# Transformer layer: two gated feed-forward blocks around low-rank attention and retention

A Trainium2 kernel in Tile, and a series of changes to it. Each change is traced through the code, then its result is given.

`gate_up` forms the gate and up projections as a 2×2 block product with seven products (`p1` to `p7`) for each of `NF` = 22 column blocks, every operand split into two F32R parts and multiplied by three TensorE matmuls. Sync DMAs bring weights into three `raw` slots, GpSimd forms their sums in four `s` slots, and `convert` splits them into eight `gu` slots. Intermediate results live in regions of `self.h` that `take` hands out in turn. For each pair of blocks `store` and `hidden_sums` write seven planes of `self.hid`, while `fetch_down` and `down_sums` prepare `self.wdt`, and `down` later loads both. Tile derives its waits from the accesses in code order, and `manual_schedule` keeps the engines it holds in code order.

## The inputs

The reference program's inputs, by name, type and shape:

~~~text
x: float32 [1, 1024, 1024]
positions: int32 [1, 1024]
ffn1_norm: float32 [1, 1024]
ffn1_w_gate: float32 [1, 1024, 2816]
ffn1_w_up: float32 [1, 1024, 2816]
ffn1_w_down: float32 [1, 2816, 1024]
mix_norm: float32 [1, 1024]
w_in: float32 [1, 1024, 2464]
q_norm: float32 [1, 256]
w_uq: float32 [1, 256, 768]
kv_norm: float32 [1, 128]
w_ukv: float32 [1, 128, 1024]
ret_decay_fwd: float32 [1, 8]
ret_decay_bwd: float32 [1, 8]
w_o: float32 [1, 1024, 1024]
ffn2_norm: float32 [1, 1024]
ffn2_w_gate: float32 [1, 1024, 2816]
ffn2_w_up: float32 [1, 1024, 2816]
ffn2_w_down: float32 [1, 2816, 1024]
final_norm: float32 [1024]
~~~

## The kernel

This version passes the check below. Parts that the changes do not touch are left out, as marked.

~~~python
import math
from contextlib import ExitStack
import numpy as np
import concourse.bass as bass
import concourse.tile as tile
from concourse import mybir
from concourse.bass_utils import run_bass_kernel_spmd
from concourse.masks import make_identity
from concourse._compat import with_exitstack
F32 = mybir.dt.float32
F32R = mybir.dt.float32r
BF16 = mybir.dt.bfloat16
I32 = mybir.dt.int32
AF = mybir.ActivationFunctionType
ALU = mybir.AluOpType
AX = mybir.AxisListType
PSUM = bass.MemoryType.PSUM
P = 128
S = 1024
NT = S // P
D = 1024
ND = D // P
DFF = 2816
NF = DFF // P
HA, HR, HD = 8, 8, 64
QL, KVL, RD = 256, 128, 32
QH = HD + RD
NC0 = QL + KVL + RD
C = 256
NCK = S // C
EPS = 1e-6
SCALE = QH ** -0.5
THETA = 10000.0
NROPE = 32
def _pieces(x, n, bits=8):
    out = []
    for _ in range(n - 1):
        m, e = math.frexp(x)
        c = math.ldexp(math.floor(m * 2 ** bits), e - bits)
        out.append(c)
        x -= c
    out.append(float(np.float32(x)))
    return out
def gap(pool, kb):
    pool.tile([P, kb * 256], F32, name="gap")
def fill_up(pool, size):
    pool.tile([P, size // 4], F32, name="fill", bufs=1)
class Layer:
    def __init__(self, ctx, tc):
        self.tc, self.nc, self.ctx, self.tctx = tc, tc.nc, ctx, ExitStack()
# ... lines 51 to 62 left out
    def rsqrt(self, pool, ss, mult, k, tag, later=False):
        v = self.nc.vector
        a = pool.tile([P, 4, k], F32, name=tag)
# ... lines 66 to 74 left out
        for _ in range(3):
# ... lines 76 to 78 left out
            else:
                ops.append(lambda: v.tensor_tensor(out=t, in0=y, in1=y, op=ALU.mult))
                ops.append(lambda: v.tensor_tensor(out=t, in0=t, in1=w, op=ALU.mult))
            ops.append(lambda: v.scalar_tensor_tensor(out=y, in0=t, scalar=1.5, in1=y,
                                                      op0=ALU.add, op1=ALU.mult))
        if later:
# ... lines 85 to 88 left out
    def mm3(self, out, l, r, start, stop):
        mm = self.nc.tensor.matmul
        mm(out, l[0], r[0], start=start, stop=False)
        mm(out, l[0], r[1], start=False, stop=False)
        mm(out, l[1], r[0], start=False, stop=stop)
    def row_squares(self, pool, t, junk):
        nc = self.nc
        s2 = pool.tile([P, 2], F32, name="s2")
# ... lines 97 to 100 left out
        ss = pool.tile([P, 1], F32, name="ss")
        nc.vector.tensor_tensor(out=ss, in0=s2[:, 0:1], in1=s2[:, 1:2], op=ALU.add)
        return ss
    def norm_parts(self, gbc, alloc, x, early):
        nc, v = self.nc, self.nc.vector
        xns, rs, chains = {}, {}, {}
        def some(k):
            for c in sorted(chains):
                for f in chains[c][:k]:
                    f()
                del chains[c][:k]
        def stats(c, later=False):
            if early:
                junk = [self.ps.tile([P, S], F32, name="mm") for _ in range(2)]
            else:
                xns[c] = alloc()
                junk = [xns[c][:, i] for i in range(2)]
            ss = self.small.tile([P, 2], F32, name="ss2", bufs=4)
            for i in range(2):
                nc.scalar.activation(out=junk[i], in_=self.h[:, 2 * c + i, :], func=AF.Square,
                                     accum_out=ss[:, i:i + 1])
            rs[c], chains[c] = self.rsqrt(self.small, ss, 1.0 / D, 2, "rs2", later=True)
            if not later:
                some(99)
        def scale(c, half):
# ... lines 126 to 130 left out
            for i in range(2):
                h, r = self.h[:, 2 * c + i, hs], rs[c][:, i:i + 1]
                if half:
                    nc.gpsimd.tensor_tensor(out=xn[:, i, hs], in0=h, in1=gbc[:, hs], op=ALU.mult)
                    v.tensor_scalar(out=xn[:, i, hs], in0=xn[:, i, hs], scalar1=r, scalar2=None,
                                    op0=ALU.mult)
                else:
                    v.scalar_tensor_tensor(out=xn[:, i, hs], in0=h, scalar=r, in1=gbc[:, hs],
                                           op0=ALU.mult, op1=ALU.mult)
                some(1)
        def turn(c, q):
            ps = self.ps.tile([P, 2, 2, P], F32, name="tp")
            for j in range(2):
                dt = 2 * q + j
                for i in range(2):
                    nc.tensor.transpose(ps[:, j, i], xns[c][:, i, dt * P:(dt + 1) * P],
                                        self.ident)
            dst = x[q][:, :, :, 2 * c * P:2 * (c + 1) * P]
            self.split(ps.rearrange("p j i n -> p j (i n)"), dst[:, :, 0], dst[:, :, 1])
            some(3)
        return stats, scale, turn
    def gain_rows(self, pool, gain):
        gbc = pool.tile([P, D], F32, name="gbc", bufs=1)
        self.nc.sync.dma_start(out=gbc, in_=gain.partition_broadcast(P))
        return gbc
    def x_tiles(self, pool):
        return [pool.tile([P, 2, 2, S], F32R, name=f"x{i}") for i in range(ND // 2)]
    @staticmethod
    def x_part(x, dt, cs):
        t = x[dt // 2]
        return t[:, dt % 2, 0, cs], t[:, dt % 2, 1, cs]
    def start(self, x):
        nc, tc = self.nc, self.tc
        keep = self.ctx.enter_context(tc.tile_pool(name="keep", bufs=1))
        fill_up(keep, 480)
        self.small = self.ctx.enter_context(tc.tile_pool(name="small", bufs=2))
        self.ps = self.ctx.enter_context(tc.tile_pool(name="ps", bufs=2, space=PSUM))
        fill_up(self.ctx.enter_context(tc.tile_pool(name="edge", bufs=1, side="right")), 480)
        self.h = self.ctx.enter_context(tc.tile_pool(name="h", bufs=1)).tile([P, NT, D], F32,
                                                                             name="h")
        self.xv = x[0].rearrange("(t p) d -> t p d", p=P)
        dram = self.ctx.enter_context(tc.tile_pool(name="dram", bufs=1,
                                                   space=bass.MemoryType.DRAM))
        self.hid = dram.tile([NF // 2, 7, P, 512], F32, name="hid")
        self.wdt = dram.tile([NF // 2, 4, P, 512], F32, name="wdt")
        self.hres = dram.tile([NT, P, D], F32, name="hres")
        self.load_x(0, 1)
        warm = self.small.tile([P, 1], F32, name="warm", bufs=1)
        nc.vector.memset(warm, 0.0)
        nc.scalar.activation(out=warm, in_=warm, func=AF.Silu)
        self.ident = keep.tile([P, P], F32, name="ident")
        make_identity(nc, self.ident)
    def load_x(self, a, b):
        for t in range(a, b):
            self.nc.sync.dma_start(out=self.h[:, t, :], in_=self.xv[t])
    def ffn(self, gain, wg, wu, wd, first, extra=None):
        nc, tc = self.nc, self.tc
        with ExitStack() as ctx:
            self.gate_up(ctx, gain, wg, wu, wd, first)
        if first:
            self.tabs = self.tctx.enter_context(tc.tile_pool(name="tabs", bufs=1))
            fill_up(self.tabs, 32)
        with ExitStack() as ctx:
            self.down(ctx, wd, first, extra)
    def gate_up(self, ctx, gain, wg, wu, wd, first):
        nc, tc, v = self.nc, self.tc, self.nc.vector
        HF = S // 2
        def open_pool(name, bufs=1, side="left"):
            return ctx.enter_context(tc.tile_pool(name=name, bufs=bufs, side=side,
                                                  reuse_waits="tile"))
        epool = open_pool("early")
        early = epool.tile([P, 4, 512], F32, name="early")
        spool = open_pool("sum", 4, "right")
        wpool = open_pool("gu", 8, "right")
        rpool = open_pool("raw", 3, "right")
        raws, sums, wts, X = {}, {}, {}, {}
        def fetch(n, f):
            raw = raws[n, f] = rpool.tile([P, D], F32, name="raw")
            w = {"g": wg, "u": wu}[n][0]
            nc.sync.dma_start(out=raw.rearrange("p (t n) -> p t n", n=P),
                              in_=w[:, f * P:(f + 1) * P].rearrange("(t p) n -> p t n", p=P))
        h1, h2 = slice(0, 512), slice(512, 1024)
        def combine(f):
            g, u = raws["g", f], raws["u", f]
            s = {k: spool.tile([P, 512], F32, name="s") for k in (1, 3, 2, 4)}
            tt = nc.gpsimd.tensor_tensor
            tt(out=s[1], in0=u[:, h1], in1=u[:, h2], op=ALU.add)
            tt(out=s[2], in0=s[1], in1=g[:, h1], op=ALU.subtract)
            tt(out=s[3], in0=g[:, h1], in1=u[:, h1], op=ALU.subtract)
            tt(out=s[4], in0=g[:, h2], in1=s[2], op=ALU.subtract)
            sums[f] = s
        def convert(f, k):
            src = (raws["g", f][:, h1] if k == "a11" else raws["g", f][:, h2] if k == "a12" else
                   raws["u", f][:, h2] if k == "a22" else sums[f][k])
            w = wpool.tile([P, 2, 512], F32R, name="gu")
            self.split(src, w[:, 0], w[:, 1])
            wts[f, k] = w
        def product(out, f, a, b, start):
            w, x = wts.pop((f, a)), X[b]
            for dt in range(4):
                l, r = w[:, :, dt * P:(dt + 1) * P], x[:, :, dt]
                for i, (p, q) in enumerate(((0, 0), (0, 1), (1, 0))):
                    nc.tensor.matmul(out, l[:, p], r[:, q], start=start and dt == 0 and i == 0,
                                     stop=dt == 3 and i == 2, skip_group_check=True)
        all_ = slice(0, D)
        room = {"u2": ((4, h1), (6, h1)), "u3": ((5, h1), (7, h1)), "up": ((0, all_), (1, all_)),
                "gate1": ((2, h1), (2, h2)), "gate2": ((3, h1), (3, h2)),
                "p1": ((4, h2), (5, h2)), "s": ((6, h2), (7, h2))}
        turns = {}
        def take(name):
            i = turns[name] = turns.get(name, -1) + 1
            row, cols = room[name][i % 2]
            return self.h[:, row, cols]
        banks, kept = {}, {}
        def p1(f):
            banks[f] = [self.ps.tile([P, HF], F32, name="dn")]
            product(banks[f][0], f, "a11", "11", True)
            kept[f, "p1"] = (early[:, 2 * f] if f < 2 else
                             take("p1"))
            nc.scalar.copy(out=kept[f, "p1"], in_=banks[f][0])
        def p2(f):
            product(banks[f][0], f, "a12", "21", False)
            kept[f, "gate1"] = (early[:, 2 * f + 1] if f < 2 else
                                take("gate1"))
            nc.scalar.activation(out=kept[f, "gate1"], in_=banks[f][0], func=AF.Silu)
        def add(out, ps, other):
            v.tensor_tensor(out=out, in0=ps, in1=other, op=ALU.add)
        def p6(f):
            b = self.ps.tile([P, HF], F32, name="tp")
            product(b, f, 2, "t2", True)
            kept[f, "u2"] = take("u2")
            add(kept[f, "u2"], b, kept[f, "p1"])
        def p7(f):
            mm = self.ps.tile([P, S], F32, name="mm")
            banks[f] += [mm[:, h1], mm[:, h2]]
            product(banks[f][1], f, 3, "t3", True)
            kept[f, "u3"] = take("u3")
            add(kept[f, "u3"], banks[f][1], kept[f, "u2"])
        def p5(f):
            product(banks[f][2], f, 1, "t1", True)
            kept[f, "up"] = take("up")
            add(kept[f, "up"][:, h2], banks[f][2], kept[f, "u3"])
        def p4(f):
            product(banks[f][1], f, "a22", "t4", False)
            up = kept[f, "up"]
            add(up[:, h1], banks[f][1], kept[f, "u2"])
            v.tensor_tensor(out=up[:, h1], in0=up[:, h1], in1=kept[f, "gate1"], op=ALU.mult)
        def p3(f):
            product(banks[f][2], f, 4, "22", False)
            up, g = kept[f, "up"], take("gate2")
            add(g, banks[f][2], kept[f, "u2"])
            nc.scalar.activation(out=g, in_=g, func=AF.Silu)
            kept[f, "hidden"] = up
            return [lambda: v.tensor_tensor(out=up[:, h2], in0=up[:, h2], in1=g, op=ALU.mult)]
        def store(f):
            up, m = kept[f, "hidden"], f // 2
            nc.sync.dma_start(out=self.hid[m, f % 2], in_=up[:, h1])
            if f % 2:
                nc.sync.dma_start(out=self.hid[m, 2], in_=up[:, h2])
        def hidden_sums(m):
            e, o = kept.pop((2 * m, "hidden")), kept.pop((2 * m + 1, "hidden"))
            s1, s2 = take("s"), take("s")
            tt = nc.gpsimd.tensor_tensor
            tt(out=s1, in0=e[:, h2], in1=o[:, h2], op=ALU.add)
            tt(out=s2, in0=s1, in1=e[:, h1], op=ALU.subtract)
            tt(out=e[:, h2], in0=e[:, h1], in1=e[:, h2], op=ALU.subtract)
            tt(out=e[:, h1], in0=o[:, h1], in1=s2, op=ALU.subtract)
            return [lambda i=i, s=s: nc.sync.dma_start(out=self.hid[m, i], in_=s)
                    for i, s in ((3, s1), (4, s2), (5, e[:, h2]), (6, e[:, h1]))]
        def fetch_down(m):
            b = kept["down"] = epool.tile([P, 4, 512], F32, name="early")
            for i in range(2):
                nc.sync.dma_start(out=b[:, 2 * i:2 * i + 2].rearrange("p k n -> p (k n)"),
                                  in_=wd[0][(2 * m + i) * P:(2 * m + i + 1) * P])
        def down_sums(m):
            b = kept.pop("down")
            tt = nc.gpsimd.tensor_tensor
            tt(out=b[:, 0], in0=b[:, 1], in1=b[:, 0], op=ALU.subtract)
            tt(out=b[:, 1], in0=b[:, 3], in1=b[:, 1], op=ALU.subtract)
            tt(out=b[:, 3], in0=b[:, 3], in1=b[:, 0], op=ALU.subtract)
            tt(out=b[:, 2], in0=b[:, 2], in1=b[:, 3], op=ALU.subtract)
            return [lambda i=i, j=j: nc.sync.dma_start(out=self.wdt[m, i], in_=b[:, j])
                    for i, j in ((0, 0), (1, 3), (2, 1), (3, 2))]
        pools = {}
        def x_block(k):
            pools[k] = tc.tile_pool(name=f"x{k}", bufs=1, reuse_waits="tile")
            pool = pools[k].__enter__()
            ctx.push(pools[k])
            X[k] = pool.tile([P, 2, 4, HF], F32R, name=f"x{k}")
        for k in ("11", "21", "t2", "t3", "t1", "t4"):
            x_block(k)
        with tc.tile_pool(name="gbc", bufs=2, reuse_waits="tile") as gpool:
            if first:
                self.load_x(1, 4)
            gbc = self.gain_rows(gpool, gain[0])
            fetch("g", 0)
            fetch("u", 0)
            if first:
                self.load_x(4, NT)
            else:
                for t in range(NT):
                    nc.sync.dma_start(out=self.hres[t], in_=self.h[:, t])
            fetch("g", 1)
            rs = {}
            def stats(t0, n):
                ss = gpool.tile([P, n], F32, name=f"ssn{n}", bufs=2)
                for i in range(n):
                    junk = self.ps.tile([P, S], F32, name="mm")
                    nc.scalar.activation(out=junk, in_=self.h[:, t0 + i, :], func=AF.Square,
                                         accum_out=ss[:, i:i + 1])
                r = self.rsqrt(gpool, ss, 1.0 / D, n, f"rsn{n}")
                for i in range(n):
                    rs[t0 + i] = r[:, i:i + 1]
            def scale(t):
                h, r = self.h[:, t], rs[t]
                v.scalar_tensor_tensor(out=h, in0=h, scalar=r, in1=gbc, op0=ALU.mult, op1=ALU.mult)
            def turn(k, t, src):
                ps = self.ps.tile([P, 4, P], F32, name="tp")
                for j in range(4):
                    nc.tensor.transpose(ps[:, j], src[:, j * P:(j + 1) * P], self.ident)
                dst = X[k][:, :, :, t * P:(t + 1) * P]
                self.split(ps, dst[:, 0], dst[:, 1])
            convert(0, "a11")
            convert(0, "a12")
            for c in range(2):
                stats(2 * c, 2)
                for t in (2 * c, 2 * c + 1):
                    scale(t)
                    turn("11", t, self.h[:, t, h1])
            for t in range(4):
                turn("21", t, self.h[:, t, h2])
            p1(0)
            combine(0)
            stats(4, 4)
            p2(0)
            convert(1, "a11")
            convert(1, "a12")
            tt = lambda eng, o, a, b: eng.tensor_tensor(out=o, in0=a, in1=b, op=ALU.subtract)
            t2s = {}
            for t in range(4):
                lo, hi = self.h[:, t], self.h[:, t + 4]
                scale(t + 4)
                t2s[t] = gpool.tile([P, 512], F32, name="t2", bufs=4)
                tt(v, lo[:, h1], hi[:, h1], lo[:, h1])
                tt(v, t2s[t], hi[:, h2], lo[:, h1])
                turn("t2", t, t2s[t])
                tt(nc.gpsimd, hi[:, h1], hi[:, h2], hi[:, h1])
                tt(nc.gpsimd, lo[:, h2], lo[:, h2], t2s[t])
            p1(1)
            for k in (2, 3):
                convert(0, k)
            for t in range(4):
                turn("t3", t, self.h[:, t + 4, h1])
            p2(1)
            p6(0)
            for t in range(4):
                turn("t1", t, self.h[:, t, h1])
            p7(0)
            for k in (1, "a22"):
                convert(0, k)
            fetch("u", 1)
            for t in range(4):
                turn("t4", t, self.h[:, t, h2])
            p5(0)
            convert(0, 4)
            combine(1)
        x_block("22")
        for t in range(4):
            turn("22", t, self.h[:, t + 4, h2])
        p4(0)
        p3(0)[0]()
        fetch("g", 2)
        store(0)
        convert(1, 2)
        fetch("u", 2)
        convert(1, 3)
        p6(1)
        p7(1)
        convert(1, 1)
        convert(1, "a22")
        p5(1)
        convert(1, 4)
        p4(1)
        combine(2)
        p3(1)[0]()
        steps = [(g, f, k) for f in range(2, NF) for g, k in (
            (p1, "a11"), (p6, 2), (p7, 3), (p2, "a12"), (p5, 1), (p4, "a22"), (p3, 4))]
        with tc.manual_schedule():
            late, stores = [], []
            for n in (0, 1):
                convert(*steps[n][1:])
            for n, (g, f, k) in enumerate(steps):
                if g is p1:
                    if f + 1 < NF:
                        fetch("g", f + 1)
                if n + 2 < len(steps):
                    convert(*steps[n + 2][1:])
                for c in late:
                    c()
                if g is p1:
                    store(f - 1)
                late = g(f) or []
                if g is p6:
                    if f + 1 < NF:
                        fetch("u", f + 1)
                    if f == 2:
                        fetch_down(0)
                    stores = hidden_sums(f // 2 - 1) if f % 2 == 0 else []
                    if f % 2 and f > 3:
                        stores = down_sums(f // 2)
                elif g is p2:
                    for c in stores:
                        c()
                    if f % 2 == 0 and f > 2:
                        fetch_down(f // 2)
                elif g is p7:
                    if f + 1 < NF:
                        combine(f + 1)
                elif g is p4 and f in (2, 3):
                    for c in down_sums(f - 2):
                        c()
                    if f == 2:
                        fetch_down(1)
        for c in late:
            c()
        store(NF - 1)
        for c in hidden_sums(NF // 2 - 1):
            c()
    def down(self, ctx, wd, first, extra):
# ... lines 460 to 462 left out
        upool = ctx.enter_context(tc.tile_pool(name="u", bufs=1))
        rpool = ctx.enter_context(tc.tile_pool(name="rawd", bufs=3, reuse_waits="tile"))
        wpool = ctx.enter_context(tc.tile_pool(name="wd", bufs=NF // 2 + 1 if tail else 3,
                                               reuse_waits="tile"))
        res = self.xv if first else self.hres
        HF, NM = 512, NF // 2
        u1, u2, u3 = (upool.tile([P, 4, HF], F32, name=f"u{i}") for i in range(3))
        def quadrant(i, j, t):
            return self.h[:, 4 * i + t, j * HF:(j + 1) * HF]
        def operands(m, a, b):
            raw = rpool.tile([P, 2, HF], F32, name="rawd")
            nc.sync.dma_start(out=raw[:, 0], in_=self.hid[m, a])
            if isinstance(b, int):
                src = self.wdt[m, b - 1]
            else:
                r, c = 2 * m + b[0], b[1] * HF
                src = wd[0][r * P:(r + 1) * P, c:c + HF]
            nc.sync.dma_start(out=raw[:, 1], in_=src)
            w = wpool.tile([P, 2, 2, HF], F32R, name="wd")
            self.split(raw.rearrange("p k n -> p (k n)"), w[:, 0].rearrange("p k n -> p (k n)"),
                       w[:, 1].rearrange("p k n -> p (k n)"))
            return w
        def mm(out, w, t, start, stop):
            ts_ = slice(t * P, (t + 1) * P)
            for i, (p, q) in enumerate(((0, 0), (0, 1), (1, 0))):
                nc.tensor.matmul(out, w[:, p, 0, ts_], w[:, q, 1], start=start and i == 0,
                                 stop=stop and i == 2, skip_group_check=True)
        def half_add(out, ps, other):
            v.scalar_tensor_tensor(out=out, in0=ps, scalar=0.5, in1=other, op0=ALU.mult,
                                   op1=ALU.add)
        def add(i, j, t, u):
            q = quadrant(i, j, t)
            nc.gpsimd.tensor_tensor(out=q, in0=q, in1=u[:, t], op=ALU.add)
        def to_quadrant(i, j):
            return lambda t, ps: half_add(quadrant(i, j, t), ps, quadrant(i, j, t))
        def after1(t, ps):
            nc.scalar.activation(out=u1[:, t], in_=ps, func=AF.Copy, scale=0.5)
        def after6(t, ps):
            half_add(u2[:, t], ps, u1[:, t])
            add(0, 1, t, u2)
            add(1, 0, t, u2)
        def after7(t, ps):
            half_add(u3[:, t], ps, u2[:, t])
            add(1, 1, t, u3)
        banks = {}
        passes = ((0, False, 0, (0, 0), after1), (1, False, 4, 2, after6),
# ... lines 509 to 511 left out
        for n, (side, on, a, b, after) in enumerate(passes):
            if not on and side == 0:
                banks[0] = [self.ps.tile([P, HF], F32, name=("dn", "tp")[t % 2]) for t in range(4)]
            elif not on:
                ms = [self.ps.tile([P, S], F32, name="mm") for _ in range(2)]
                banks[1] = [ms[t // 2][:, t % 2 * HF:(t % 2 + 1) * HF] for t in range(4)]
            if tail and n == len(passes) - 1:
                ws = [operands(m, a, b) for m in range(NM)]
                for t in range(4):
# ... lines 521 to 524 left out
            for m in range(NM):
                w = operands(m, a, b)
                for t in range(4):
                    mm(banks[side][t], w, t, not on and m == 0, m == NM - 1)
                if n == 0 and m == 2:
                    for t in range(NT):
                        nc.sync.dma_start(out=self.h[:, t], in_=res[t])
                if n == 1 and m == 2 and extra:
                    with tc.tile_pool(name="tab", bufs=1) as pool:
                        extra(pool.tile([P, 2 * D], F32, name="tab"))
            for t in range(4):
                after(t, banks[side][t])
    def tables(self, buf, positions, dec_f, dec_b):
        nc, v = self.nc, self.nc.vector
        n, H2, at = NROPE, 2 * HR, 0
        def scratch(*shape):
            nonlocal at
            size = math.prod(shape)
            t = buf[:, at:at + size]
            at += size
            return t if len(shape) == 1 else t.rearrange("p (a b) -> p a b", a=shape[0])
        d, a, z, z2 = (scratch(H2) for _ in range(4))
        nc.sync.dma_start(out=d[:, 0:HR], in_=dec_f[0].partition_broadcast(P))
        nc.sync.dma_start(out=d[:, HR:H2], in_=dec_b[0].partition_broadcast(P))
        v.scalar_tensor_tensor(out=a, in0=d, scalar=-1.0, in1=d, op0=ALU.mult, op1=ALU.max)
        nc.scalar.activation(out=z, in_=a, func=AF.Exp, scale=-1.0)
# ... lines 551 to 559 left out
        lg = self.lg = self.tabs.tile([P, H2], F32, name="lg")
        v.scalar_tensor_tensor(out=lg, in0=a, scalar=-2.0, in1=d, op0=ALU.mult, op1=ALU.add)
        pairs = lg.rearrange("p (s g a) -> p s g a", s=2, a=2)
        self.cdec = self.tabs.tile([P, 2, HR // 2], F32, name="cdec")
# ... lines 564 to 568 left out
        lgr = self.lgr = self.tabs.tile([P, HR], F32, name="lgr")
        v.tensor_copy(out=lgr[f_], in_=lg[f_, 0:HR])
        v.tensor_copy(out=lgr[b_], in_=lg[b_, HR:H2])
        i_, dist = scratch(1), scratch(4)
        nc.gpsimd.iota(i_, pattern=[[0, 1]], base=0, channel_multiplier=1,
                       allow_small_or_imprecise_dtypes=True)
        tab = self.kdec = self.tabs.tile([P, 2, H2], F32, name="kdec")
# ... lines 576 to 588 left out
        at += 1
        nc.sync.dma_start(out=pi_.bitcast(I32), in_=positions[0].rearrange("(t p) -> p t", p=P))
        v.tensor_copy(out=pf, in_=pi_.bitcast(I32))
        for f in range(n):
            nc.gpsimd.memset(inv[:, f:f + 1], float(np.float32(THETA ** (-f / n))))
        nc.gpsimd.memset(hp, math.pi / 2)
        self.cos = self.tabs.tile([P, NT, n], F32, name="cos")
        self.sin = self.tabs.tile([P, NT, n], F32, name="sin")
# ... lines 597 to 614 left out
    def masks(self):
        nc, v, lg = self.nc, self.nc.vector, self.lg
        W = C + P
# ... lines 618 to 631 left out
    def rope(self, pool, src, dst, cos, sin, nh, half):
        nc, v = self.nc, self.nc.vector
        a = pool.tile([P, nh, 2, half], F32, name="ropeA")
        b = pool.tile([P, nh, 2, half], F32, name="ropeB")
# ... lines 636 to 642 left out
    def mix(self, mix_norm, w_in, q_norm, w_uq, kv_norm, w_ukv, w_o):
        nc, tc = self.nc, self.tc
        rctx, kctx, xctx, cctx, mctx = (ExitStack() for _ in range(5))
        def open_pool(name, bufs=1, side="right"):
            return tc.tile_pool(name=name, bufs=bufs, side=side)
        with open_pool("edge2") as edge, open_pool("rg") as rg_pool:
            fill_up(edge, 32)
            self.rg = rg_pool.tile([P, NT, HR * HD], F32, name="rg")
            c_pool = cctx.enter_context(open_pool("c", side="left"))
            self.c = c_pool.tile([P, NT, NC0], F32, name="c")
# ... lines 653 to 663 left out
            with open_pool("qn") as qn_pool, open_pool("rawo", 4) as raws:
                self.qn = qn_pool.tile([P, NT, HA, QH], F32, name="qn")
# ... lines 666 to 679 left out
    def project(self, mix_norm, w_in, q_norm, kv_norm, rctx, kctx, xctx):
        nc, tc = self.nc, self.tc
        w = w_in[0].rearrange("(t p) n -> p t n", p=P)
        CW = 256
        wctx = ExitStack()
        xpool = xctx.enter_context(tc.tile_pool(name="x", bufs=1, side="right"))
        x = self.x_tiles(xpool)
        with (tc.tile_pool(name="gap", bufs=1) as pg, tc.tile_pool(name="w0", bufs=2) as p0,
              tc.tile_pool(name="xn", bufs=2, side="right") as pn):
            gap(pg, 23)
            w0 = p0.tile([P, 2, ND, NC0], F32R, name="w0", bufs=1)
            for dt in range(0, ND, 2):
                raw = p0.tile([P, 2, NC0], F32, name="raw0")
# ... lines 693 to 695 left out
            stats, scale, turn = self.norm_parts(
                gbc, lambda: pn.tile([P, 2, D], F32, name="xn"), x, False)
            order = (2, 3, 0, 1)
            def products(t):
                ts_ = slice(t * P, (t + 1) * P)
                o = self.ps.tile([P, 512], F32, name="dn")
                for dt in range(ND):
                    self.mm3(o[:, 0:NC0], self.x_part(x, dt, ts_),
                             (w0[:, 0, dt], w0[:, 1, dt]), dt == 0, dt == ND - 1)
                nc.scalar.copy(out=self.c[:, t], in_=o[:, 0:NC0])
# ... lines 706 to 716 left out
        wpool = wctx.enter_context(tc.tile_pool(name="win", bufs=2, side="right"))
        tiles = {}
        def load(ch, dt):
            raw = wpool.tile([P, 2, CW], F32, name="rawin")
            c0 = NC0 + ch * CW
            nc.sync.dma_start(out=raw, in_=w[:, dt:dt + 2, c0:c0 + CW])
            wts = []
            for i in range(2):
                wts.append(wpool.tile([P, 2, CW], F32R, name="win", bufs=5))
                self.split(raw[:, i], wts[i][:, 0], wts[i][:, 1])
            return wts
        nh = CW // HD
        for ch in range(8):
            if ch % 2 == 0:
                ms = [self.ps.tile([P, S], F32, name="mm") for _ in range(2)]
                os_ = [ms[t // 4][:, (t % 4) * CW:(t % 4 + 1) * CW] for t in range(NT)]
            else:
                ms = [self.ps.tile([P, 512], F32, name=("dn", "tp")[i % 2]) for i in range(4)]
# ... lines 735 to 750 left out
            if ch == 0:
                self.rq, self.rk, self.mask, self.rv = (
                    ctx.enter_context(tc.tile_pool(name=nm, bufs=1)).tile([P, HR, k], F32, name=nm)
# ... lines 754 to 760 left out
            for t in range(NT):
# ... lines 762 to 766 left out
                elif kind == 2:
                    vv = self.rv[:, t, cs].rearrange("p (h d) -> p h d", h=nh)
                    nc.scalar.copy(out=self.rv[:, t, cs], in_=os_[t])
                    mu = self.small.tile([P, nh], F32, name="mu")
# ... lines 771 to 779 left out
    def retention(self, xpool):
# ... lines 781 to 784 left out
        def carve(name, dtype, *names):
            buf = xpool.tile([P, 4 * S], dtype, name=name, bufs=1)
            at = 0
            for nm in names:
                nm, size = nm if isinstance(nm, tuple) else (nm, S)
                places.setdefault(nm, []).append(buf[:, at:at + size])
                at += size
        def take(nm, *shape):
            i = turns[nm] = turns.get(nm, -1) + 1
            t = places[nm][i % len(places[nm])]
            names = " ".join("abc"[:len(shape)])
            return t.rearrange(f"p ({names}) -> p {names}", **dict(zip("abc", shape)))
        def queries(half):
            qz.append([take("qz", 2, 512) for _ in range(2)])
            for a in range(2):
                nc.gpsimd.memset(qz[half][a][(1 - a) * HD:(2 - a) * HD].bitcast(F32), 0.0)
        def transposes(src, hp, half, ps=None):
            cs = slice(hp * P, (hp + 1) * P)
            if ps is None:
                ps = self.ps.tile([P, 512], F32, name="tp")
# ... lines 805 to 820 left out
        def fill(eng, k=1):
            q = queues[eng]
            for _, f in q[:k]:
                f()
            del q[:k]
        def need(eng, key):
            q = queues[eng]
            last = max((i for i, (x, _) in enumerate(q) if x == key), default=-1)
            fill(eng, last + 1)
        def whole(h):
            return h % 2 == 1
# ... lines 832 to 836 left out
            def hi():
                nc.scalar.copy(out=vhl[:, :, 0], in_=self.rv[:, :, hc])
                queues["pool"].append((("v", h), lambda: nc.gpsimd.tensor_tensor(
                    out=vhl[:, :, 1], in0=self.rv[:, :, hc], in1=vhl[:, :, 0].bitcast(F32),
                    op=ALU.subtract)))
# ... lines 842 to 845 left out
        def decayed(h):
            hc = slice(h * HD, (h + 1) * HD)
            vd = vds[h] = take("vd", NT, 2, HD)
            for s_ in range(2):
                for r in range(R2):
                    queues["act"].append((("vd", h), lambda s_=s_, r=r: nc.scalar.activation(
                        out=vd[:, r::R2, s_], in_=self.rv[:, r::R2, hc], func=AF.Copy,
                        scale=self.kdec[:, r, s_ * HR + h:s_ * HR + h + 1])))
        def states(hp, ps=None):
            if ps is None:
                ps = self.ps.tile([P, 512], F32, name="tp")
# ... lines 857 to 886 left out
        def scores(h, half, c):
            k, q = kTs[h // 2, half], qz[half][h % 2]
            if c == 0:
                ps = self.ps.tile([P, S], F32, name="mm")
# ... lines 891 to 897 left out
        def masked(h, half, c):
# ... lines 899 to 901 left out
            sf = take("sw", R2, C) if whole(h) else pool.tile([P, R2, C], F32, name="sf", bufs=2)
# ... lines 903 to 910 left out
        def cross(h, half):
            q = qz[half][h % 2]
            u = us[h, half] = self.ps.tile([P, 512], F32, name="dn")
# ... lines 914 to 920 left out
        def decay(h, half):
            need("act", ("qdec", h))
            u3 = us[h, half].rearrange("p (c i) -> p c i", c=2)
            v.tensor_tensor(out=u3, in0=u3, in1=vs[h][1].unsqueeze(1).broadcast_to([P, 2, C]),
                            op=ALU.mult)
# ... lines 926 to 942 left out
        def output(h, half):
            ot = units[h, half] = pool.tile([P, 512], F32, name="ot")
            nc.scalar.copy(out=ot, in_=us.pop((h, half)))
        def place(src, hp, half):
            return src[:, half * 4:half * 4 + 4, hp * P:(hp + 1) * P]
        def back(h, half):
            ot = units.pop((h, half))
            ps = self.ps.tile([P, 512], F32, name="tp")
            for j in range(4):
                nc.tensor.transpose(ps[:, j * P:(j + 1) * P], ot[:, j * P:(j + 1) * P], self.ident)
            def reduce():
                v.tensor_reduce(out=self.rq[:, half * 4:half * 4 + 4, h * HD:(h + 1) * HD],
                                in_=ps.rearrange("p (j s e) -> p j e s", j=4, s=2), axis=AX.X,
                                op=ALU.add)
            return reduce
        def square(hp, half):
            sq = sums[hp, half] = pool.tile([P, 4, P], F32, name="sq", bufs=1)
            queues["act"].append((("sq", hp, half), lambda: nc.scalar.activation(
                out=sq, in_=place(self.rq, hp, half), func=AF.Square)))
        def total(hp, half):
            need("act", ("sq", hp, half))
            if half == 0:
                sums[hp] = self.small.tile([P, 2, 4, 2], F32, name="ss16")
# ... lines 966 to 987 left out
        def unit(i):
            return seq[i] if 0 <= i < n else None
# ... lines 990 to 994 left out
        ps = self.ps.tile([P, S], F32, name="mm")
# ... lines 996 to 1002 left out
        states(0, self.ps.tile([P, S], F32, name="mm")[:, 0:512])()
# ... lines 1004 to 1006 left out
        places["shl"].append(pool.tile([P, S], F32R, name="shl", bufs=1))
        places["qdec"].append(pool.tile([P, C], F32, name="qdec", bufs=1))
        qdist = pool.tile([P, C], F32, name="qdist", bufs=1)
# ... lines 1010 to 1016 left out
        for i in range(-1, n + 7):
            now, past, old = unit(i), unit(i - 1), unit(i - 2)
            if i == n - 2:
                yield xpool.tile([P, 4 * S], F32, name="x0", bufs=1)
# ... lines 1021 to 1070 left out
    def low_rank_norms(self, pool, q_norm, kv_norm):
# ... lines 1072 to 1076 left out
        s2 = self.small.tile([P, 2, NT], F32, name="ss16")
        for t in range(NT):
            sq = pool.tile([P, QL], F32, name="ropeA")
# ... lines 1080 to 1093 left out
    def mla_prepare(self, raw, w_uq, w_ukv):
        nc, v, c = self.nc, self.nc.vector, self.c
        NQ = HA * QH
# ... lines 1097 to 1101 left out
        def heads(t):
            return t.rearrange("p (h d) -> p h d", h=HA)
        def transposes(col, tiles, rows=P):
            ps = self.ps.tile([P, 512], F32, name="tp")
            for j, (t, k) in enumerate(tiles):
                nc.tensor.transpose(ps[0:rows, j * P:(j + 1) * P],
                                    c[:, t, col + k * P:col + k * P + rows], self.ident)
            return ps
        cqTs = {}
        def cq(u):
            ps = transposes(0, [(2 * u + i, j) for i in range(2) for j in range(2)])
            cqTs[u] = qpool.tile([P, 2, 2, 2, P], F32R, name="cqT")
            dst = cqTs[u].rearrange("p s i j n -> p s (i j n)")
            self.split(ps, dst[:, 0], dst[:, 1])
        wv = pool.tile([P, 2, HA * HD], F32R, name="wv", bufs=1)
        wq = qpool.tile([P, 2, 2, NQ], F32R, name="wq", bufs=1)
        again = pool.tile([P, S], F32, name="rawm", bufs=1)
# ... lines 1119 to 1126 left out
        self.ckvT = keep.tile([P, 2, S], F32R, name="ckvT")
        self.wk = keep.tile([P, 2, HA * HD], F32R, name="wk")
        self.kT = [keep.tile([P, 2, S], F32R, name=f"kT{i}") for i in range(2)]
        self.vhl = vpool.tile([P, NT, HA, 2, HD], F32R, name="vhl")
        def ckv(half):
            ps = transposes(QL, [(half * 4 + j, 0) for j in range(4)])
            hs = slice(half * 512, (half + 1) * 512)
            self.split(ps, self.ckvT[:, 0, hs], self.ckvT[:, 1, hs])
        def kpe(half):
            ps = transposes(NC0 - QH, [(half * 4 + j, 0) for j in range(4)], QH)
            hs, pe = slice(half * 512, (half + 1) * 512), slice(HD, QH)
            for kt in self.kT:
                self.split(ps[pe], kt[pe, 0, hs], kt[pe, 1, hs], scale=-SCALE)
        def queries(t):
            cqT = cqTs[t // 2]
            q_ps = self.ps.tile([P, S], F32, name="mm")[:, 32:32 + NQ]
# ... lines 1143 to 1151 left out
        def values(t):
            ts_ = slice(t * P, (t + 1) * P)
            v_ps = self.ps.tile([P, 512], F32, name="dn")
            self.mm3(v_ps, (self.ckvT[:, 0, ts_], self.ckvT[:, 1, ts_]),
                     (wv[:, 0], wv[:, 1]), True, True)
            self.split(heads(v_ps), self.vhl[:, t, :, 0], self.vhl[:, t, :, 1])
# ... lines 1158 to 1172 left out
    def attention(self, small, pool, after):
# ... lines 1174 to 1176 left out
        def keys2(hp):
            tmp = second.pop(hp)
            for half in range(2):
                hs = slice(half * 512, (half + 1) * 512)
                self.split(tmp[0:HD, hs], self.kT[1][0:HD, 0, hs], self.kT[1][0:HD, 1, hs],
                           eng=nc.gpsimd)
        def keys(hp):
            tmp = pool.tile([P, S], F32, name="k2", bufs=1)
            second[hp] = tmp
            for half in range(2):
                hs = slice(half * 512, (half + 1) * 512)
                ps = self.ps.tile([P, 512], F32, name="dn")
# ... lines 1189 to 1194 left out
        def queries(h, halves=(0, 1)):
            if halves[0] == 0:
                qTs[h] = pool.tile([P, 2, S], F32R, name="qTa")
            qT = qTs[h]
            for half in halves:
                ps = self.ps.tile([P, 512], F32, name="tp")
# ... lines 1201 to 1206 left out
        def scores(h, t):
            kT, qT = self.kT[h % 2], qTs[h]
            ts_ = slice(t * P, (t + 1) * P)
            ps = self.ps.tile([P, S], F32, name="mm")
# ... lines 1211 to 1214 left out
            mx = small.tile([P, 1], F32, name="mx", bufs=4)
            v.tensor_reduce(out=mx, in_=ps, axis=AX.X, op=ALU.min)
            pr = pool.tile([P, S], F32, name="pr")
            if t % 2 == 0:
                sums[h, t // 2] = small.tile([P, 2], F32, name="sum", bufs=6)
# ... lines 1220 to 1222 left out
        def flip(h, t):
            pr = pts.pop((h, t))
            if t % 2 == 0:
                pts[h, "T", t // 2] = pool.tile([P, 2, NT, 2 * P], F32R, name="pT")
            pT = pts[h, "T", t // 2]
            for half in range(2):
                ps = self.ps.tile([P, 512], F32, name="tp")
# ... lines 1230 to 1236 left out
        def values(h, u):
            pT = pts.pop((h, "T", u))
            ps = self.ps.tile([P, 512], F32, name="dn")
# ... lines 1240 to 1245 left out
            ot = small.tile([P, 2 * P], F32, name="ota")
            nc.scalar.copy(out=ot, in_=o)
            pts[h, "O", u] = ot
        def finish(h, u):
            ot = pts.pop((h, "O", u))
            ps = self.ps.tile([P, 512], F32, name="dn")
            for j in range(2):
                nc.tensor.transpose(ps[:, j * P:(j + 1) * P], ot[:, j * P:(j + 1) * P], self.ident)
            on = small.tile([P, 2, HD], F32, name="ona")
            v.tensor_reduce(out=on, in_=ps[:, 0:2 * P].rearrange("p (j s e) -> p j e s", j=2, s=2),
                            axis=AX.X, op=ALU.add)
            ri = small.tile([P, 2], F32, name="ri", bufs=6)
# ... lines 1258 to 1283 left out
    def out_project(self, raws, keep, rg_pool, w_o):
        nc, tc, v = self.nc, self.tc, self.nc.vector
        w = w_o[0].rearrange("(t p) n -> p t n", p=P)
        CW = 256
        NCH = D // CW
        mixed = self.qn.rearrange("p t (g a) d -> p t g (a d)", a=2)
        def fetch(ch):
            out = []
            for dt in range(0, ND, 2):
                out.append(raws.tile([P, 2, CW], F32, name="rawo"))
                nc.sync.dma_start(out=out[-1], in_=w[:, dt:dt + 2, ch * CW:(ch + 1) * CW])
            return out
        def weights(ch):
            if ch % 2:
                t = rg_pool.tile([P, 2, ND, CW], F32R, name="rg")
                return t[:, 0], t[:, 1]
            return [keep.tile([P, ND, CW], F32R, name=nm) for nm in ("ckvT", "kT0")]
        def fill(wt, dt):
            self.split(raw[dt // 2], wt[0][:, dt:dt + 2], wt[1][:, dt:dt + 2])
# ... lines 1303 to 1308 left out
        ms = [keep.tile([P, 2, ND, P], F32R, name="kT1")]
        def transposes(t):
            for half in (1, 0):
                ps = self.ps.tile([P, 512], F32, name="tp")
                for j in range(4):
                    src = self.rg[:, t, j * P:(j + 1) * P] if half else mixed[:, t, j, 0:P]
                    nc.tensor.transpose(ps[:, j * P:(j + 1) * P], src, self.ident)
                js = slice(half * 4, half * 4 + 4)
                self.split(ps.rearrange("p (j n) -> p j n", j=4), ms[t][:, 0, js],
                           ms[t][:, 1, js])
        transposes(0)
        yield
        with ExitStack() as ctx:
            ms += [ctx.enter_context(tc.tile_pool(name=f"m{t}", bufs=1)).tile(
                [P, 2, ND, P], F32R, name=f"m{t}") for t in range(1, NT)]
            transposes(1)
            for ch in range(NCH):
                if ch + 1 < NCH:
                    raw = fetch(ch + 1)
                for t in range(NT):
                    o = self.ps.tile([P, 512], F32, name="dn")
# ... lines 1330 to 1341 left out
    def final(self, gain, out):
        nc, tc = self.nc, self.tc
        ov = out[0].rearrange("(t p) d -> t p d", p=P)
        with tc.tile_pool(name="fin", bufs=4, side="right") as pool:
            gbc = self.gain_rows(pool, gain)
            for t in (4, 5, 6, 7, 0, 1, 2, 3):
                xn = pool.tile([P, D], F32, name="fo")
# ... lines 1349 to 1365 left out
def kernel_body(ctx, tc, x, positions, ffn1_norm, ffn1_w_gate, ffn1_w_up, ffn1_w_down,
                      mix_norm, w_in, q_norm, w_uq, kv_norm, w_ukv, ret_decay_fwd, ret_decay_bwd,
                      w_o, ffn2_norm, ffn2_w_gate, ffn2_w_up, ffn2_w_down, final_norm, out):
    k = Layer(ctx, tc)
    k.start(x)
    k.ffn(ffn1_norm, ffn1_w_gate, ffn1_w_up, ffn1_w_down, True,
          lambda buf: k.tables(buf, positions, ret_decay_fwd, ret_decay_bwd))
    k.mix(mix_norm, w_in, q_norm, w_uq, kv_norm, w_ukv, w_o)
    k.ffn(ffn2_norm, ffn2_w_gate, ffn2_w_up, ffn2_w_down, False)
    k.final(final_norm, out)
_INS = ["x", "positions", "ffn1_norm", "ffn1_w_gate", "ffn1_w_up", "ffn1_w_down", "mix_norm",
        "w_in", "q_norm", "w_uq", "kv_norm", "w_ukv", "ret_decay_fwd", "ret_decay_bwd", "w_o",
        "ffn2_norm", "ffn2_w_gate", "ffn2_w_up", "ffn2_w_down", "final_norm"]
def kernel(**inputs):
# ... lines 1380 to 1382 left out
    for name in _INS:
        a = np.ascontiguousarray(inputs[name])
        arrays[f"in_{name}"] = a
        args.append(nc.dram_tensor(f"in_{name}", a.shape, mybir.dt.from_np(a.dtype),
                                   kind="ExternalInput").ap())
    args.append(nc.dram_tensor("out_0", (1, S, D), F32, kind="ExternalOutput").ap())
# ... lines 1389 to 1393 left out
~~~

## The check

Each version is built for the chip and then run in the instruction-level simulator with its race detector on. The run must end, and the outputs must be finite and agree with the reference within bounds. A version can fail by a data race (a PSUM bank conflict among them), a semaphore race, a deadlock, NaN or inf, wrong values, a read of memory that it has not written, or a refusal by the build. The simulator fills memory that was never written with NaN and refuses most reads of bytes that still belong to an earlier tile. Tile gives a tile its slot at its first write; tiles of one tag take their slots in the order in which the code first writes them, while other ready work may be reordered; a deadlock over slots is found when the kernel is built.

## Change 1, to the kernel above

~~~diff
--- before.py
+++ after.py
@@ -280,8 +280,8 @@
             up, g = kept[f, "up"], take("gate2")
             add(g, banks[f][2], kept[f, "u2"])
             nc.scalar.activation(out=g, in_=g, func=AF.Silu)
+            v.tensor_tensor(out=up[:, h2], in0=up[:, h2], in1=g, op=ALU.mult)
             kept[f, "hidden"] = up
-            return [lambda: v.tensor_tensor(out=up[:, h2], in0=up[:, h2], in1=g, op=ALU.mult)]
         def store(f):
             up, m = kept[f, "hidden"], f // 2
             nc.sync.dma_start(out=self.hid[m, f % 2], in_=up[:, h1])
@@ -398,64 +398,53 @@
         for t in range(4):
             turn("22", t, self.h[:, t + 4, h2])
         p4(0)
-        p3(0)[0]()
-        fetch("g", 2)
-        store(0)
-        convert(1, 2)
-        fetch("u", 2)
-        convert(1, 3)
-        p6(1)
-        p7(1)
-        convert(1, 1)
-        convert(1, "a22")
-        p5(1)
-        convert(1, 4)
-        p4(1)
-        combine(2)
-        p3(1)[0]()
-        steps = [(g, f, k) for f in range(2, NF) for g, k in (
-            (p1, "a11"), (p6, 2), (p7, 3), (p2, "a12"), (p5, 1), (p4, "a22"), (p3, 4))]
-        with tc.manual_schedule():
-            late, stores = [], []
-            for n in (0, 1):
-                convert(*steps[n][1:])
-            for n, (g, f, k) in enumerate(steps):
-                if g is p1:
-                    if f + 1 < NF:
-                        fetch("g", f + 1)
-                if n + 2 < len(steps):
-                    convert(*steps[n + 2][1:])
-                for c in late:
-                    c()
-                if g is p1:
-                    store(f - 1)
-                late = g(f) or []
-                if g is p6:
-                    if f + 1 < NF:
-                        fetch("u", f + 1)
-                    if f == 2:
-                        fetch_down(0)
-                    stores = hidden_sums(f // 2 - 1) if f % 2 == 0 else []
-                    if f % 2 and f > 3:
-                        stores = down_sums(f // 2)
-                elif g is p2:
-                    for c in stores:
-                        c()
-                    if f % 2 == 0 and f > 2:
-                        fetch_down(f // 2)
-                elif g is p7:
-                    if f + 1 < NF:
-                        combine(f + 1)
-                elif g is p4 and f in (2, 3):
-                    for c in down_sums(f - 2):
-                        c()
-                    if f == 2:
-                        fetch_down(1)
-        for c in late:
-            c()
-        store(NF - 1)
-        for c in hidden_sums(NF // 2 - 1):
-            c()
+        p3(0)
+        def block(f):
+            stores = []
+            if f + 1 < NF:
+                fetch("g", f + 1)
+            store(f - 1)
+            if f % 2 == 0:
+                stores += hidden_sums(f // 2 - 1)
+            if f + 1 < NF:
+                fetch("u", f + 1)
+            if f == 2:
+                fetch_down(0)
+            if f > 1:
+                convert(f, "a11")
+            convert(f, 2)
+            if f > 1:
+                p1(f)
+            convert(f, 3)
+            p6(f)
+            for g in stores:
+                g()
+            if f > 1:
+                convert(f, "a12")
+            m = f // 2 if f == NF - 1 else f // 2 - 1
+            stores = down_sums(m) if f % 2 == 0 or f == NF - 1 else []
+            p7(f)
+            convert(f, 1)
+            if f > 1:
+                p2(f)
+            convert(f, "a22")
+            p5(f)
+            for g in stores:
+                g()
+            if f > 1 and f % 2 and f < NF - 1 or f == NF - 2:
+                fetch_down(f // 2)
+            convert(f, 4)
+            p4(f)
+            if f + 1 < NF:
+                combine(f + 1)
+            p3(f)
+        block(1)
+        with tc.manual_schedule(engines={nc.gpsimd.engine, nc.sync.engine}):
+            for f in range(2, NF):
+                block(f)
+            store(NF - 1)
+            for g in hidden_sums(NF // 2 - 1):
+                g()
     def down(self, ctx, wd, first, extra):
         nc, tc = self.nc, self.tc
         v = nc.vector
~~~

The step list, with its two-step-ahead conversions, is replaced by a function `block(f)`; `p3` multiplies at once, and `manual_schedule` holds only the GpSimd and sync engines. Two things are to be checked: whether `fetch("u", f + 1)`, queued ahead of `convert(f, "a12")`, can get its `raw` slot without a circular wait, and whether every `fetch_down(m)` meets its `down_sums(m)` before `kept["down"]` is replaced.

`raw` has three slots. When block `f` of the loop issues `fetch("u", f + 1)`, g and u of `f` and g of `f + 1` are live, so it takes the slot of `raws["g", f]`, last read by the later `convert(f, "a12")`. That conversion needs g, loaded in block `f - 1`, and a `gu` slot. With seven conversions a block and eight slots, the tile eight back is `(f - 1, 3)`, read by `p7(f - 1)`; for `f` = 2 it is `(1, 2)`, read by `p6(1)`. The conversions before it read g or the sums of `combine(f)`, issued in block `f - 1`; the `hidden_sums` and `down_sums` calls ahead of `combine(f)` on GpSimd wait for earlier results and for DMAs ahead of the load. Nothing in this chain stands behind the load, so no circle closes.

`fetch_down(0)` and `down_sums(0)` both stand in block 2. Odd blocks 3 to 19 fetch 1 to 9, and even blocks 4 to 20 sum 1 to 9. Block 20 then fetches 10, and block 21 sums it. Each sum pops `kept["down"]`, and its four stores precede the next fetch on sync, so the single `early` slot comes free; for `fetch_down(0)` the slot's last reader is `p4(1)`, in block 1.

Verdict: it passes the check.

Result: the version passed the check.

## Change 2, on top of change 1

~~~diff
--- before.py
+++ after.py
@@ -406,10 +406,10 @@
             store(f - 1)
             if f % 2 == 0:
                 stores += hidden_sums(f // 2 - 1)
+            if f == 2:
+                fetch_down(0)
             if f + 1 < NF:
                 fetch("u", f + 1)
-            if f == 2:
-                fetch_down(0)
             if f > 1:
                 convert(f, "a11")
             convert(f, 2)
@@ -421,8 +421,7 @@
                 g()
             if f > 1:
                 convert(f, "a12")
-            m = f // 2 if f == NF - 1 else f // 2 - 1
-            stores = down_sums(m) if f % 2 == 0 or f == NF - 1 else []
+            stores = down_sums(f // 2 if f % 2 else 0) if f > 1 and (f % 2 or f == 2) else []
             p7(f)
             convert(f, 1)
             if f > 1:
@@ -431,7 +430,7 @@
             p5(f)
             for g in stores:
                 g()
-            if f > 1 and f % 2 and f < NF - 1 or f == NF - 2:
+            if f % 2 == 0:
                 fetch_down(f // 2)
             convert(f, 4)
             p4(f)
~~~

`fetch_down(0)` moves ahead of `fetch("u", f + 1)`, later `fetch_down` calls move to even blocks, and `down_sums` runs in block 2 and in the odd blocks after it. Two things are to be checked: whether each `m` from 0 to 10 is fetched once and summed before the next fetch, and whether `fetch_down(0)` can get the `early` slot without blocking the sync queue for good.

In block 2 `fetch_down(0)` stands ahead of `fetch("u", 3)`, `down_sums(0)` follows `p6(2)`, its stores follow `p5(2)`, and then `f % 2 == 0` gives `fetch_down(1)`. Block 3 sums `f // 2` = 1. From there each even block 4 to 20 fetches 2 to 10, and each odd block 5 to 21 sums the same number. Block 1 does neither, since `f > 1` fails for the sum and 1 is odd for the fetch. So 0 to 10 are each fetched once and popped from `kept["down"]` before the next fetch sets it.

The first `early` tile holds `p1` and `gate1` of blocks 0 and 1. Its readers are `p6` and `p4` of those blocks, the last being the multiply in `p4(1)`. That step needs the u weights of block 1 and `X["t4"]`, both fed by loads that stand before block 2's sync entries, so `fetch_down(0)` waits only for earlier work. `fetch("u", 3)` behind it then waits for `convert(2, "a12")`, which reads g 2 and needs no `early` tile. Each later `fetch_down` finds the previous tile's four stores ahead of it on sync.

Verdict: it passes the check.

Result: the version passed the check.

## Change 3, to the kernel above

~~~diff
--- before.py
+++ after.py
@@ -423,12 +423,11 @@
                 if g is p1:
                     if f + 1 < NF:
                         fetch("g", f + 1)
+                    store(f - 1)
                 if n + 2 < len(steps):
                     convert(*steps[n + 2][1:])
                 for c in late:
                     c()
-                if g is p1:
-                    store(f - 1)
                 late = g(f) or []
                 if g is p6:
                     if f + 1 < NF:
~~~

In the step loop, `store(f - 1)` moves up to directly after `fetch("g", f + 1)`, ahead of the conversion and of the calls in `late`. Two things are to be checked: whether `up[:, h2]` holds its final product when `store` reads it for odd `f - 1`, and whether `hidden_sums` still overwrites `e[:, h1]` only after `store` has read it.

`p3` ends with `return [lambda: v.tensor_tensor(out=up[:, h2], in0=up[:, h2], in1=g, op=ALU.mult)]`, and the loop keeps that list in `late` until the next step. The step after `p3` of block `f - 1` is `p1` of block `f`. There `store(f - 1)` now comes first and `for c in late:` afterwards. For odd `f - 1` the store copies `up[:, h2]` to `self.hid[m, 2]`. The last write in front of it is the `add` of `p5`, so the plane receives the up projection without its SiLU gate. Tile then makes the multiply wait for that read. This befalls blocks 3, 5, ..., 19, so planes `self.hid[1, 2]` to `self.hid[9, 2]` are wrong. Block 1 is multiplied by `p3(1)[0]()` before the loop, and block 21 before `store(NF - 1)`.

`hidden_sums(f // 2 - 1)` runs in the `p6` step of even `f`. The store of `e[:, h1]` stands in the `p1` step of `f - 1`, so that overwrite still follows it. The planes it writes use gated values, while `down` loads plane 2 ungated: finite, ordered and wrong.

Verdict: it gives wrong values.

Result: the version gave wrong values.

~~~text
output 0 (1, 1024, 1024): relative error 8.916e-01 (under 2e-2 is asked for); farthest at (0, 664, 200): 8.722010612487793 for -8.583148002624512
~~~

## Change 4, to the kernel above

~~~diff
--- before.py
+++ after.py
@@ -212,13 +212,14 @@
         h1, h2 = slice(0, 512), slice(512, 1024)
         def combine(f):
             g, u = raws["g", f], raws["u", f]
-            s = {k: spool.tile([P, 512], F32, name="s") for k in (1, 3, 2, 4)}
+            s = sums[f] = {k: spool.tile([P, 512], F32, name="s") for k in (1, 3, 2, 4)}
             tt = nc.gpsimd.tensor_tensor
             tt(out=s[1], in0=u[:, h1], in1=u[:, h2], op=ALU.add)
             tt(out=s[2], in0=s[1], in1=g[:, h1], op=ALU.subtract)
             tt(out=s[3], in0=g[:, h1], in1=u[:, h1], op=ALU.subtract)
-            tt(out=s[4], in0=g[:, h2], in1=s[2], op=ALU.subtract)
-            sums[f] = s
+        def combine4(f):
+            s = sums[f]
+            nc.gpsimd.tensor_tensor(out=s[4], in0=raws["g", f][:, h2], in1=s[2], op=ALU.subtract)
         def convert(f, k):
             src = (raws["g", f][:, h1] if k == "a11" else raws["g", f][:, h2] if k == "a12" else
                    raws["u", f][:, h2] if k == "a22" else sums[f][k])
@@ -233,13 +234,13 @@
                     nc.tensor.matmul(out, l[:, p], r[:, q], start=start and dt == 0 and i == 0,
                                      stop=dt == 3 and i == 2, skip_group_check=True)
         all_ = slice(0, D)
-        room = {"u2": ((4, h1), (6, h1)), "u3": ((5, h1), (7, h1)), "up": ((0, all_), (1, all_)),
-                "gate1": ((2, h1), (2, h2)), "gate2": ((3, h1), (3, h2)),
-                "p1": ((4, h2), (5, h2)), "s": ((6, h2), (7, h2))}
+        room = {"u2": ((4, h1), (6, h1)), "u3": ((5, h1),), "up": ((0, all_), (1, all_), (7, all_)),
+                "gate1": ((2, h1),), "gate2": ((3, h1),), "p1": ((4, h2),),
+                "s": ((6, h2), (5, h2))}
         turns = {}
         def take(name):
             i = turns[name] = turns.get(name, -1) + 1
-            row, cols = room[name][i % 2]
+            row, cols = room[name][i % len(room[name])]
             return self.h[:, row, cols]
         banks, kept = {}, {}
         def p1(f):
@@ -361,6 +362,7 @@
                 turn("21", t, self.h[:, t, h2])
             p1(0)
             combine(0)
+            combine4(0)
             stats(4, 4)
             p2(0)
             convert(1, "a11")
@@ -394,6 +396,7 @@
             p5(0)
             convert(0, 4)
             combine(1)
+            combine4(1)
         x_block("22")
         for t in range(4):
             turn("22", t, self.h[:, t + 4, h2])
@@ -412,45 +415,47 @@
         convert(1, 4)
         p4(1)
         combine(2)
+        combine4(2)
         p3(1)[0]()
-        steps = [(g, f, k) for f in range(2, NF) for g, k in (
-            (p1, "a11"), (p6, 2), (p7, 3), (p2, "a12"), (p5, 1), (p4, "a22"), (p3, 4))]
+        fetch("g", 3)
+        steps = [(p1, 2, "a11"), (p6, 2, 2)]
+        for f in range(2, NF):
+            steps += [(p7, f, 3), (p2, f, "a12"), (p5, f, 1)]
+            steps += [(p1, f + 1, "a11"), (p4, f, "a22"), (p6, f + 1, 2)][0 if f + 1 < NF else 1:
+                                                                        3 if f + 1 < NF else 2]
+            steps += [(p3, f, 4)]
         with tc.manual_schedule():
             late, stores = [], []
             for n in (0, 1):
                 convert(*steps[n][1:])
             for n, (g, f, k) in enumerate(steps):
-                if g is p1:
-                    if f + 1 < NF:
-                        fetch("g", f + 1)
                 if n + 2 < len(steps):
                     convert(*steps[n + 2][1:])
                 for c in late:
                     c()
-                if g is p1:
+                late = g(f) or []
+                more = f + 1 < NF
+                if g is p7:
+                    if more:
+                        fetch("u", f + 1)
+                        combine(f + 1)
                     store(f - 1)
-                late = g(f) or []
-                if g is p6:
-                    if f + 1 < NF:
-                        fetch("u", f + 1)
                     if f == 2:
                         fetch_down(0)
-                    stores = hidden_sums(f // 2 - 1) if f % 2 == 0 else []
-                    if f % 2 and f > 3:
-                        stores = down_sums(f // 2)
                 elif g is p2:
+                    stores = hidden_sums(f // 2 - 1) if f % 2 == 0 else down_sums(f // 2)
+                elif g is p5 and more:
+                    combine4(f + 1)
+                elif g is p4:
+                    if f + 2 < NF:
+                        fetch("g", f + 2)
                     for c in stores:
                         c()
-                    if f % 2 == 0 and f > 2:
+                    if f == 2:
+                        for c in down_sums(0):
+                            c()
+                    if f % 2 == 0 and more:
                         fetch_down(f // 2)
-                elif g is p7:
-                    if f + 1 < NF:
-                        combine(f + 1)
-                elif g is p4 and f in (2, 3):
-                    for c in down_sums(f - 2):
-                        c()
-                    if f == 2:
-                        fetch_down(1)
         for c in late:
             c()
         store(NF - 1)
~~~

`s[4]` moves from `combine` to a new `combine4`, `room` is re-divided with three `up` rows, and steps of neighbouring blocks are interleaved. Two things are to be checked: whether `combine4(f + 1)`, issued before `convert(f, 4)`, can get its `s` slot without a circular wait, and whether each `room` region is reused only after the last reader of its previous value, stores from `hidden_sums` included.

Conversions run two steps ahead, so `convert(f, 4)` is issued in the step of `p4(f)`, after `combine4(f + 1)` in that of `p5(f)`. By then `s[1]`, `s[2]` and `s[3]` of `f + 1` hold three of four slots, and `s[4]` of `f + 1` waits for `convert(f, 4)`. That conversion reads `s[4]` of `f`, written earlier, and takes the `gu` slot of `(f, 2)`, read by `p6(f)`; for `f` = 2 it is that of `(2, "a11")`, read by `p1(2)`. It passes no `eng`; the same call form in `turn` reads PSUM, which the Trainium skill's PSUM page closes to GpSimd. So it is not queued behind `combine4` and no circle closes.

`up` takes rows 0, 1 and 7, so `p5(f)` reuses the row of `f - 3`. If that block was even, its `hidden_sums` stores leave in the step of `p4(f - 1)`, before `p5(f)`; if odd, `store(f - 3)` and `hidden_sums` stand in block `f - 2`. Each single region is read before its next write: `u3` by `p5`, `gate1` by `p4`, `p1` by `p6`, `gate2` by the late multiply. `u2` alternates, and `s` is stored before the next `hidden_sums`.

Verdict: it passes the check.

Result: the version passed the check.

## Change 5, on top of change 2

~~~diff
--- before.py
+++ after.py
@@ -280,8 +280,8 @@
             up, g = kept[f, "up"], take("gate2")
             add(g, banks[f][2], kept[f, "u2"])
             nc.scalar.activation(out=g, in_=g, func=AF.Silu)
-            v.tensor_tensor(out=up[:, h2], in0=up[:, h2], in1=g, op=ALU.mult)
             kept[f, "hidden"] = up
+            return [lambda: v.tensor_tensor(out=up[:, h2], in0=up[:, h2], in1=g, op=ALU.mult)]
         def store(f):
             up, m = kept[f, "hidden"], f // 2
             nc.sync.dma_start(out=self.hid[m, f % 2], in_=up[:, h1])
~~~

`p3` no longer issues the multiply of `up[:, h2]` by `g` itself but returns it in a list of one lambda. Two things are to be checked: whether every caller of `p3`, both the direct `p3(0)` and `block`, runs the returned lambda, and whether that multiply precedes the reads of `up[:, h2]` in `store` and `hidden_sums`.

`p3` adds into `g`, applies `AF.Silu`, sets `kept[f, "hidden"] = up` and hands back the multiply as a lambda. In the version it starts from, `p3` has two call sites. One is the bare statement `p3(0)` after `p4(0)`, the other the bare `p3(f)` that ends `block(f)` for `f` = 1 to 21. Both discard the returned list, and `block` keeps no `late` list that could run it. In all 22 blocks of each `ffn` the multiply is therefore never issued, and `gate2` is computed without a reader.

`up[:, h2]` keeps what `p5` left there: `add(kept[f, "up"][:, h2], banks[f][2], kept[f, "u3"])`, the ungated up projection for the second 512 tokens. For odd `f`, `store` copies it to `self.hid[m, 2]`. `hidden_sums` adds `e[:, h2]` and `o[:, h2]` into `s1` and carries these ungated values on into `s2`, the new `e[:, h2]` and the new `e[:, h1]`, so planes 3 to 6 are built from it too.

Every region was written and every access is ordered, so no race or NaN arises. `down` multiplies hidden values that lack their gate, and the output is wrong.

Verdict: it gives wrong values.

Result: the version gave wrong values.

~~~text
output 0 (1, 1024, 1024): relative error 1.011e+00 (under 2e-2 is asked for); farthest at (0, 517, 109): 14.09975814819336 for -4.1057257652282715
~~~
